# A change to a kernel

A Trainium2 kernel in raw Bass. Each change is traced through the code before it is run; then its result is given, and at the end why.

## The inputs

From the reference program:

~~~python
D_MODEL = 1024
BATCH = 1
SEQ = 1024
DEPTH = 1
DEC_BATCH = 8
DEC_SEQ = 4
PAST_LEN = 2048
PAGE_SIZE = 128
EXPAND = 2
D_MIX = EXPAND * D_MODEL
D_ATTN = D_MIX // 2
D_CONV = D_MIX - D_ATTN
HEAD_DIM = 64
N_HEADS = D_ATTN // HEAD_DIM
N_KV = 2
HPG = N_HEADS // N_KV
D_KV = N_KV * HEAD_DIM
BLK = 64
N_SEL = 16
WINDOW = 512
CMP_HID = 2 * HEAD_DIM
CONV_W = 3
N_BUCKETS = 32
MAX_DIST = 128
Q_BLOCK = 128
EPS = 1e-6
NEG = -1e30
PROJ_SIZES = (D_ATTN, D_KV, D_KV, D_KV, D_KV, D_KV, D_KV, 3 * N_HEADS, D_CONV, D_CONV, D_CONV, D_MIX)
D_IN = sum(PROJ_SIZES)
kernel_name = "hymba_nsa_shortconv_adaln_step"
_drawn_inputs = setup_inputs
def setup_inputs(seed: int = 0) -> dict:
    key = jax.random.key(seed)
    ks = jax.random.split(key, 32)
    n_pages = PAST_LEN // PAGE_SIZE
    n_used = DEC_BATCH * n_pages
    n_pool = n_used + n_used // 4
    win_buf = min(WINDOW, PAST_LEN)
    def nrm(k, shape, s=1.0):
        return s * jax.random.normal(k, shape, jnp.float32)
    page_table = jax.random.permutation(ks[0], n_pool)[:n_used].reshape(DEC_BATCH, n_pages).astype(jnp.int32)
    kv_page = (DEPTH, n_pool, PAGE_SIZE, N_KV, HEAD_DIM)
    kv_win = (DEPTH, DEC_BATCH, win_buf, N_KV, HEAD_DIM)
    return {
        "x_prompt": nrm(ks[1], (BATCH, SEQ, D_MODEL)),
        "x_sample": nrm(ks[2], (DEC_BATCH, DEC_SEQ, D_MODEL)),
        "cache_k_cmp": nrm(ks[3], kv_page),
        "cache_v_cmp": nrm(ks[4], kv_page),
        "cache_k_slc": nrm(ks[5], kv_page),
        "cache_v_slc": nrm(ks[6], kv_page),
        "cache_k_win": nrm(ks[7], kv_win),
        "cache_v_win": nrm(ks[8], kv_win),
        "state_conv": nrm(ks[9], (DEPTH, DEC_BATCH, CONV_W - 1, D_CONV)),
        "page_table": page_table,
        "c_prompt": nrm(ks[10], (BATCH, D_MODEL)),
        "c_sample": nrm(ks[11], (DEC_BATCH, D_MODEL)),
        "ada_w": nrm(ks[12], (DEPTH, D_MODEL, 3 * D_MODEL), 0.5 * D_MODEL ** -0.5),
        "ada_b": nrm(ks[13], (DEPTH, 3 * D_MODEL), 0.02),
        "norm_g": 1.0 + nrm(ks[14], (DEPTH, D_MODEL), 0.02),
        "w_in": nrm(ks[15], (DEPTH, D_MODEL, D_IN), D_MODEL ** -0.5),
        "cmp_pe_k": nrm(ks[16], (DEPTH, BLK, HEAD_DIM), 0.1),
        "cmp_w1_k": nrm(ks[17], (DEPTH, BLK * HEAD_DIM, CMP_HID), (BLK * HEAD_DIM) ** -0.5),
        "cmp_w2_k": nrm(ks[18], (DEPTH, CMP_HID, HEAD_DIM), CMP_HID ** -0.5),
        "cmp_pe_v": nrm(ks[19], (DEPTH, BLK, HEAD_DIM), 0.1),
        "cmp_w1_v": nrm(ks[20], (DEPTH, BLK * HEAD_DIM, CMP_HID), (BLK * HEAD_DIM) ** -0.5),
        "cmp_w2_v": nrm(ks[21], (DEPTH, CMP_HID, HEAD_DIM), CMP_HID ** -0.5),
        "conv_w": nrm(ks[22], (DEPTH, CONV_W, D_CONV), 0.5),
        "w_out": nrm(ks[23], (DEPTH, D_MIX, D_MODEL), D_MIX ** -0.5),
        "rel_bias": nrm(ks[24], (N_BUCKETS, N_HEADS), 0.5),
        "final_g": 1.0 + nrm(ks[25], (D_MODEL,), 0.02),
    }
def setup_inputs(seed=0):
    import zlib
    import numpy as np
    out = dict(_drawn_inputs(seed))
    spreads = {}
    factors = {'cache_k_cmp': 4.714,
     'cache_v_cmp': 3.38,
     'cache_k_slc': 7.066,
     'cache_v_slc': 6.008,
     'cmp_pe_k': 8.0,
     'cmp_pe_v': 8.0,
     'rel_bias': 3.376,
     'final_g': 2.803}
    for name, (base, spread) in spreads.items():
        noise = np.random.default_rng([zlib.crc32(name.encode()), seed]).standard_normal(out[name].shape)
        drawn = base * np.exp(spread * noise) if base else spread * noise
        out[name] = __import__('jax').numpy.asarray(drawn.astype(out[name].dtype))
    for name, factor in factors.items():
        out[name] = (out[name] * factor).astype(out[name].dtype)
    return out
~~~

## The kernel

This version passes the check below. Parts that the changes do not touch are left out, as marked.

~~~python
from contextlib import ExitStack
import concourse.bass as bass
from concourse import mybir
ALU = mybir.AluOpType
ACT = mybir.ActivationFunctionType
AX = mybir.AxisListType
F32 = mybir.dt.float32
F32R = mybir.dt.float32r
I32 = mybir.dt.int32
P = 128
D = 1024
S = 1024
NB, TS = 8, 4
SAMP = NB * TS
TOK = S + SAMP
KC = D // P
NTT = S // P + 1
CH = TOK // 3
PAST, PAGE, WIN, BLK = 2048, 128, 512, 64
NH, NG, HD = 16, 2, 64
HPG = NH // NG
DKV = NG * HD
NPT = 16
NPB = S // BLK
NSB = PAST // BLK
EPS = 1e-6
NEG = -1e30
O_KV = 1024
KV0, KV1 = 3 * DKV, 3 * DKV + 3 * NH
KVW = KV0 + KV1
O_H = O_KV + KVW
O_B, O_C, O_Z = O_H + D, O_H + 2 * D, O_H + 3 * D
C_KC, C_VC, C_KS, C_VS, C_KW, C_VW, C_G = (i * DKV for i in range(7))
CC, HC, BC, ZC, ZA, QQ = range(6)
NK = 6
XR, XW = 255, 384
CB = 2 * P + NPB + 1
# ... lines 38 to 40 left out
def build(nc: "bass.Bass", x_prompt, x_sample, cache_k_cmp, cache_v_cmp, cache_k_slc, cache_v_slc, cache_k_win,
# ... lines 42 to 49 left out
    def sb(name, shape, dt=F32, cx=None):
        return (cx or ctx).enter_context(nc.sbuf_tensor(name, shape, dt))
# ... lines 52 to 55 left out
    def flat(ap, off, dims):
        return bass.AP(ap.tensor, off, [list(x) for x in dims])
    def f32(ap):
        return ap.bitcast(F32)
    with ctx:
        PS = ctx.enter_context(nc.psum_tensor("PS", [P, 8, 512], F32))
# ... lines 62 to 67 left out
        ident = sb("ident", [P, P])
        qs = sb("qs", [P, 8, SAMP])
# ... lines 70 to 79 left out
        vcs = sb("vcs", [NSB, NB, DKV])
        kcp = sb("kcp", [P, NG, 2 * NPB], F32R)
        vcp = sb("vcp", [P, NG, HD])
# ... lines 83 to 85 left out
        kvt = sb("kvt", [P, NTT - 1, KVW], cx=cV)
# ... lines 87 to 98 left out
        rows = sb("rows", [NH, XW], cx=c0)
# ... lines 100 to 134 left out
        gate = sb("gate", [9, D], cx=c2)
        c2.close()
# ... lines 137 to 148 stand in the diff
        pr2 = sb("pr2", [P, 4, S], cx=c4)
        NSEL, NWIN = PAST // P, WIN // P
        kb1 = sb("kb1", [P, NSEL, DKV], cx=c4)
        kwb = [sb(f"kwb{i}", [P, NWIN, DKV], cx=c4) for i in range(2)]
        edge = sb("edge", [P, P], cx=c4)
        edger = sb("edger", [P, P], F32R, c4)
        identr = sb("identr", [P, P], F32R, c4)
        anyc = sb("anyc", [P, 1], cx=c4)
# ... lines 157 to 168 left out
        near = sb("near", [P, NH, 2 * P], cx=c4)
        xq[0] = near[:, :, :].rearrange("p (a b) c -> p a (b c)", a=2)
        sb("apart", [P, 536], cx=c4)
        before = sb("before", [P, NSB, NSB], cx=c4)[0:64, :, :]
# ... lines 173 to 175 left out
        nb = sb("nb", [P, P], cx=c4)
        nbnew = sb("nbnew", [P, 4, SAMP], cx=c4)
# ... lines 178 to 180 left out
        qbd = sb("qbd", [P, NB, 64], cx=c4)
# ... lines 182 to 186 left out
        def weights(j, cx=None):
# ... lines 188 to 195 left out
        SEL, WN = PAST + SAMP, WIN + SAMP
# ... lines 197 to 199 left out
        wtab = sb("wtab", [P, NWIN, P], cx=c5)
# ... lines 201 to 208 left out
        cm = sb("cm", [P, 4, NSB], cx=c5)
# ... lines 210 to 244 left out
        ct_pe, ct_dve, ada_mm, ada_ev, ada_t, ada_col = (sem(n) for n in
# ... lines 246 to 251 left out
        w_hi, w_lo, p2_mm = sem("w_hi"), sem("w_lo"), sem("p2_mm")
        p2_ev = [sem(f"p2_ev{i}") for i in range(2)]
        q_hi, y_rdy, tail_rdy, tail_t, tail_ev = (sem(n) for n in
            ("q_hi", "y_rdy", "tail_rdy", "tail_t", "tail_ev"))
        ych_st, zab_st, q_st = sem("ych_st"), sem("zab_st"), sem("q_st")
        tb_mm, tb_ev, tb_rel = sem("tb_mm"), sem("tb_ev"), sem("tb_rel")
        out_st, xz = sem("out_st"), sem("xz")
        nout = [0]
        idx_ld, idx_a, idx_b, kc_st = sem("idx_ld"), sem("idx_a"), sem("idx_b"), sem("kc_st")
        xq_ld = [sem(f"xq_ld{i}") for i in range(4)]
        xp_ld = [sem(f"xp_ld{i}") for i in range(4)]
        w2_ld, x3_t, x3_mm, pe_rdy, hs_rdy, c3_mm, c3_hi, c3_ev = (sem(n) for n in
            ("w2_ld", "x3_t", "x3_mm", "pe_rdy", "hs_rdy", "c3_mm", "c3_hi", "c3_ev"))
        xe = [sem(f"xe{i}") for i in range(2)]
        c4_ld, kt_t, kt_hi, kt_lo, nr_rdy, sg_rdy, pad0 = (sem(n) for n in
# ... lines 267 to 269 left out
        q_ld = [sem(f"q_ld{i}") for i in range(4)]
        za_ld = [sem(f"za_ld{i}") for i in range(2)]
        mix_st = [sem(f"mix_st{i}") for i in range(2)]
        c5_ld, g_st, gr_ld = sem("c5_ld"), sem("g_st"), sem("gr_ld")
        kg_ld = [sem(f"kg_ld{i}") for i in range(3)]
        vg_ld = [sem(f"vg_ld{i}") for i in range(4)]
        kw_ld = [sem(f"kw_ld{i}") for i in range(3)]
# ... lines 277 to 283 stand in the diff
            sem(n) for n in "c6_ld wo_hi wo_lo m_hi m_lo y_mm y_ev y_sum y_act y_ms y_out y_st".split())
        def early(pq):
            return (range(0), range(0, 3), range(3, 7), range(7, 16))[pq]
        def wo_landed(j):
            x, base = wo_ld[j % 8]
# ... lines 289 to 340 left out
            def link(self, ins):
                self.n += 1
                ins.then_inc(self.s, 1)
                self.eng.wait_ge(self.s, self.n)
# ... lines 345 to 364 left out
        def _(sp):
# ... lines 366 to 381 left out
            sp.dma_start(rowd, bass.AP(rv.tensor, rv.offset, [list(rv.ap[0]), [0, P], [1, XW]])).then_inc(row_st, 16)
            sp.wait_ge(wk_lo, 2)
            sp.wait_ge(row_st, 16)
            sp.wait_ge(tb_ev, 2)
            sp.wait_ge(kv_mm, 2)
            def load_w(j, kind, first):
                n = NK * j + kind
                if not first:
# ... lines 390 to 395 stand in the diff
            sp.dma_start(gate[:, :], flat(ada_b, 2 * D, [(0, 9), (1, D)])).then_inc(c_ld, 16)
            for k in range(4):
                sp.dma_start(gw[k][:, :], ada3[:, k, 2 * D:3 * D]).then_inc(adaw_ld[k], 16)
            for j in range(8):
# ... lines 400 to 430 stand in the diff
                    sp.wait_ge(s_mm, 8 * (u - 3))
                sp.dma_start(f32(qb[u % 4][:, :, :]), flat(f32(qst), 4 * jp * P * S + i * P, [(S, P), (P * S, 4), (1, P)])).then_inc(q_ld[u % 4], 16)
# ... lines 433 to 445 left out
            def load_tables():
# ... lines 447 to 450 left out
                for b2 in range(2):
                    half = slice(64 * b2, 64 * b2 + 64)
# ... lines 453 to 455 left out
                for b in range(NB):
                    half = slice(64 * (b % 2), 64 * (b % 2) + 64)
                    for a in range(3):
                        sp.dma_start(gr[half, b // 2, a:a + 1], flat(gated, TS * b * 3 * NH + NH * a, [(1, NH), (3 * NH, TS), (1, 1)]), allow_slow_non_contiguous=True).then_inc(gr_ld, 16)
                sp.dma_start(before, flat(k_before, 0, [(0, 64), (1, NSB * NSB)])).then_inc(c5_ld, 16)
                sp.dma_start(spread, k_spread.rearrange("p (q c) -> p q c", q=4)).then_inc(c5_ld, 16)
                sp.wait_ge(nbn_rdy, 1)
                for b in range(NB):
                    half = slice(64 * (b % 2), 64 * (b % 2) + 64)
                    sp.dma_start(nbnew[half, b // 2, TS * b:TS * b + TS], flat(rowd, XR, [(P * XW, NH), (XW - 1, TS), (1, TS)])).then_inc(gr_ld, 16)
                for b in range(2):
                    load_kw(b)
            for u in range(3):
                load_q(u)
            load_za(0)
            for u in range(NU):
                jp, i = unit(u)
                if u + 3 < NU:
                    load_q(u + 3)
# ... lines 475 to 558 left out
        def _(po):
# ... lines 560 to 599 left out
            for j in range(8):
# ... lines 601 to 608 left out
                for g in range(2):
                    half = slice(64 * g, 64 * g + 64)
# ... lines 611 to 625 left out
            for e in (0, 1):
                po.wait_ge(p2_ev[e], 24)
            for c in range(2):
                for q in range(4):
                    if 4 * c + q >= 4:
                        po.wait_ge(x3_t, 16 * (4 * c + q - 3))
                    if 4 * c + q >= 2:
                        gather_quarter(c, q)
# ... lines 634 to 647 stand in the diff
            def first(u):
                w, i = 2 * u + 1, unit(u)[1]
                r, n = w % 3, 2 * i + 2
                if u >= 3:
                    po.wait_ge(t_mm, tile0[w - 2])
                    po.memset(prc[r][:, :, 0:NPB], 0.0)
                po.wait_ge(c_rd, u + 1)
                po.tensor_tensor(cs[:, :, 0:n], cs[:, :, 0:n], ext(nm[:, r, 4:8], (0, n)), ALU.subtract).then_inc(mc_rdy, 1)
            def scale(w):
# ... lines 657 to 661 left out
                if w % 2:
                    n = 2 * unit(w // 2)[1] + 2
                    po.wait_ge(r_rdy, factors_of(w) + 1)
                    po.tensor_tensor(prc[r][:, :, 0:n], prc[r][:, :, 0:n], ext(rg[:, r, 4:8], (0, n)), ALU.mult).then_inc(c_pool, 1)
            def gather_k(b):
                if b >= 3:
                    po.wait_ge(t5, keys_turned(b - 3, False))
                po.indirect_dma_start(flat2(kb[b % 3]), None, ksrc, bass.IndirectOffsetOnAxis(idxs[:, b:b + 1], 0)).then_inc(kg_ld[b % 3], 16)
            def gather_v(b):
                if b >= 4:
                    po.wait_ge(o5_mm, b // 2 - 1)
                po.indirect_dma_start(flat2(vb[b % 4]), None, vsrc, bass.IndirectOffsetOnAxis(idxs[:, b:b + 1], 0)).then_inc(vg_ld[b % 4], 16)
            gather_k(0)
            gather_k(1)
            first(0)
            scale(0)
            for w in range(NI):
                if w + 1 < NI:
                    scale(w + 1)
# ... lines 681 to 683 left out
            po.wait_ge(pv_mm, tile0[NI])
# ... lines 685 to 691 stand in the diff
            gather_v(1)
# ... lines 693 to 714 left out
        def _(pe):
# ... lines 716 to 783 left out
            def project(j, kind, first):
# ... lines 785 to 789 left out
                bank = 3 * (kind % 2)
# ... lines 791 to 801 left out
            def tails(j):
# ... lines 803 to 805 left out
                pe.transpose(PS[0:18, 6, 0:P], tail[:, :], ident[:, :]).then_inc(tail_t, 1)
            for j in range(8):
                for kind in range(NK):
# ... lines 809 to 811 left out
                    if j == 1 and kind < 3:
# ... lines 813 to 873 stand in the diff
                if h == 0:
                    pe.wait_ge(q_ld[u % 4], 16 * (u // 4 + 1))
                if score_prior[n] >= 0:
                    pe.wait_ge(e_done, score_prior[n] + 1)
                b0 = score_bank[n]
                q = qb[u % 4][:, h, :]
                kh, kl = (ksh, ksl) if w % 2 == 0 else (kwh, kwl)
                k, parts = keys_of(w)
                a = (i + 1) * P - k
                for c, m in enumerate(parts):
                    masked = w % 2 and i >= 4 and c == 0
                    x = 512 - m if c < len(parts) - 1 else 0
                    pe.matmul(PS[:, b0 + c, x:x + m], q, kh[:, g, a:a + m], start=True, stop=False)
                    ins = pe.matmul(PS[:, b0 + c, x:x + m], q, kl[:, g, a:a + m], start=False, stop=not masked)
                    if masked:
                        ins = pe.matmul(PS[:, b0 + c, x:x + P], identr[:, :], edger[:, :], start=False, stop=True)
                    a += m
                if w % 2 and h == 3:
                    for hh in range(4):
                        c0_ = 384 + 2 * NPB * hh
                        ins = pe.matmul(PS[:, b0 + 1, c0_:c0_ + 2 * NPB], qb[u % 4][:, hh, :], kcp[:, hh // 2, :], start=True, stop=True)
                ins.then_inc(s_mm, 1)
            def turn_p(w, t):
# ... lines 897 to 904 left out
                for h in range(4):
                    cmp_ = w % 2 and t == tiles_of(w) - 1
                    src = prc[w % 3][:, h, :] if cmp_ else pr[w % 3][:, h, t * P:(t + 1) * P]
                    ins = pe.transpose(PS[:, turn_bank(tc), h * P:(h + 1) * P], src, ident[:, :])
                ins.then_inc(t_mm, 1)
            def values(w, t):
# ... lines 911 to 916 left out
                for g in range(NG):
                    if last:
                        v = vcp[:, g, :]
                    elif w % 2:
                        v = kvt[:, max(0, i - 4) + t, C_VW + HD * g:C_VW + HD * g + HD]
                    else:
                        v = kvt[:, t, C_VS + HD * g:C_VS + HD * g + HD]
# ... lines 924 to 934 stand in the diff
                    if w + 2 < NI:
                        scores(w + 2, h)
                    for t in part:
                        turn_p(w, t)
                        held.append((w, t))
# ... lines 940 to 1108 left out
        def _(act):
# ... lines 1110 to 1157 left out
            def ev(j, kind):
                n = NK * j + kind
                src = PS[:, 3 * (kind % 2):3 * (kind % 2) + 3, 0:CH]
# ... lines 1161 to 1183 left out
            for j in range(8):
                for kind in range(NK):
                    if not (j == 7 and kind == NK - 1):
                        jn, kn = (j, kind + 1) if kind + 1 < NK else (j + 1, 0)
                        split(jn, kn, j == 0 and kind == 0)
# ... lines 1189 to 1203 stand in the diff
                    act.wait_ge(c3_mm, 1)
# ... lines 1205 to 1231 stand in the diff
                act.wait_ge(m_rdy, n + 1)
                if h == 0 and w >= 3:
# ... lines 1234 to 1236 left out
                act.activation(pr[r][:, h, 0:k], score_cols(b0, w), ACT.Exp, scale=-1.0, bias=nm[:, r, h:h + 1], accum_out=rsum[:, r, h:h + 1]).then_inc(e_done, 1)
# ... lines 1238 to 1242 left out
            def scale(w, h):
                k, r = keys_of(w)[0], w % 3
                act.wait_ge(r_rdy, factors_of(w))
                ins = act.activation(pr[r][:, h, 0:k], pr[r][:, h, 0:k], ACT.Copy, scale=rg[:, r, h:h + 1])
                if h == 3:
                    ins.then_inc(n_act, 1)
            def copy_p(w, t):
                tc = tile0[w] + t
                act.wait_ge(t_mm, tc + 1)
# ... lines 1252 to 1264 stand in the diff
                for h, part in enumerate(slots(w)):
                    if w % 2 == 0 and h == 1:
# ... lines 1267 to 1358 left out
        def _(dve):
            chain = Chain(dve, dch)
# ... lines 1361 to 1367 left out
            def normed(tt):
                n = rows_of(tile_at(tt))
                one = slice(tt, tt + 1)
                dve.wait_ge(x_act, 2 * tt + 1)
                dve.tensor_scalar(ms[0:n, one], ssq[0:n, one], 1.0 / D, EPS, ALU.mult, ALU.add).then_inc(x_ms, 1)
                dve.wait_ge(x_act, 2 * tt + 2)
                link(dve.reciprocal(rstd[0:n, one], rms[0:n, one]))
                dve.tensor_scalar(xb[tt % 2][0:n, :], xb[tt % 2][0:n, :], rstd[0:n, one], None, ALU.mult).then_inc(x_n, 1)
# ... lines 1376 to 1382 stand in the diff
            dve.wait_ge(ada_mm, KC)
            for c in (2, 3):
# ... lines 1385 to 1387 left out
            link(dve.tensor_tensor(scA[:, :, :], both[:, 8:16, :], ext(scale1[:, :], (0, 9)), ALU.add))
            link(dve.tensor_tensor(scA[:, :, :], scA[:, :, :], ext(vcol[:, :, 9], (0, 9)), ALU.mult))
            dve.tensor_tensor(scB[:, :, :], both[:, 0:8, :], ext(vcol[:, :, 29], (0, 9)), ALU.add).then_inc(ada_col, 1)
            dve.wait_ge(ada_col, 1)
            for tt in range(NTT):
# ... lines 1393 to 1406 left out
                bank = 3 + 2 * (tt % 2)
# ... lines 1408 to 1435 left out
            def ev(j, kind):
# ... lines 1437 to 1468 left out
                elif kind == QQ:
# ... lines 1470 to 1473 left out
                    dve.scalar_tensor_tensor(v(qlo), src, -0.125, f32(v(qhi)), ALU.mult, ALU.subtract).then_inc(p2_ev[1], 1)
# ... lines 1475 to 1478 left out
            for j in range(8):
                for kind in range(NK):
                    if not (j == 7 and kind == NK - 1):
# ... lines 1482 to 1487 stand in the diff
                    for c in range(4):
# ... lines 1489 to 1505 stand in the diff
                    dve.wait_ge(c3_mm, 1)
# ... lines 1507 to 1539 stand in the diff
                dve.wait_ge(s_mm, n + 1)
# ... lines 1541 to 1552 left out
                cols, low = score_cols(b0, w), nm[:, r, h:h + 1]
# ... lines 1554 to 1558 left out
                if both:
# ... lines 1560 to 1564 left out
                    late = cs[:, :, m0:m0 + cb].rearrange("p (g j) n -> p g j n", g=NG)
# ... lines 1566 to 1589 left out
            def gate_o(u):
# ... lines 1591 to 1594 left out
                dve.tensor_tensor(mixs[u % 2][:, :, :], PS[:, 6, 0:2 * P].rearrange("p (j c) -> p j c", j=2), zau[u % 2][:, :, :], ALU.mult).then_inc(r_ev, 1)
            for w in range(2):
# ... lines 1597 to 1605 stand in the diff
                        gate_o(w // 2 - 1)
# ... lines 1607 to 1621 left out
            def wo_low(j):
                dve.wait_ge(wo_hi, j + 1)
                dve.tensor_tensor(wol[j][:, :], wor[j][:, :], f32(woh[j][:, :]), ALU.subtract).then_inc(wo_lo, 1)
            def choose():
                dve.wait_ge(pick_mm, 1)
# ... lines 1627 to 1633 stand in the diff
                link(dve.tensor_reduce(rc5[:, 0, :], cm[:, :, :], AX.X, ALU.add))
                link(dve.reciprocal(rc5[:, 1, :], rc5[:, 0, :]))
                dve.tensor_tensor(pn[:, :, :], cm[:, :, :], ext(rc5[:, 1, :], (0, NSB)), ALU.mult).then_inc(pick_rdy, 1)
                dve.wait_ge(pick_mm, 2)
                link(dve.tensor_copy(imp[0:64, :], PS[0:64, 5, P:P + NSB]))
# ... lines 1639 to 1647 left out
                dve.tensor_scalar(out64[0:64, :], rank[0:64, :], 14.5, NEG, ALU.is_ge, ALU.mult).then_inc(pick_rdy, 1)
                dve.wait_ge(pick_mm, 3)
                link(dve.tensor_copy(bmask[:, :, :].rearrange("p q (n b) -> p (q n) b", b=4), ext(PS[:, 5, 256:256 + P], (0, 4))))
                dve.wait_ge(pad0, 3)
            def pair_rows(pq):
                s, r = s5[pq % 2], pq % 2
# ... lines 1654 to 1664 stand in the diff
                                              top(0), ALU.add, ALU.max, top(0)))
                link(dve.tensor_tensor_reduce(s[:, SEL:SEL + WIN], PS[:, 4, :], wtab[:, :, :].rearrange("p i c -> p (i c)"), 1.0,
                                              top(1), ALU.add, ALU.max, top(1)))
                dve.sem_inc(s5_ev, 1)
                dve.tensor_scalar(n5[:, r, 2:4], n5[:, r, 0:2], -1.0, None, ALU.mult).then_inc(m5, 1)
# ... lines 1670 to 1679 left out
            def gate_rows(pq):
                dve.wait_ge(ot_t, pq + 1)
                for g in range(NG):
                    half = slice(64 * g, 64 * g + 64)
# ... lines 1684 to 1815 left out
~~~

## The check

Each version is built for the chip and then run in the instruction-level simulator with its race detector on. The run must end, and the outputs must be finite and agree with the reference within bounds. A version can fail by a data race, a semaphore race, a deadlock, NaN or inf, wrong values, a read of memory that it has not written, or a refusal by the build. The simulator fills memory that was never written with NaN and refuses most reads of bytes that still belong to an earlier tile. The race detector takes semaphore waits and drains, with what follows from them, as order. Queue order serves between TensorE's matmuls and transposes, except in the row-tile case below; on another engine it does not order a compute instruction's write after an earlier compute instruction's read, whatever the distance. It also counts as data races, when nothing orders them, two engines on one PSUM bank and 32-partition quadrant, reads included; two matmuls from different row tiles of one tiling mode into one bank and quadrant; and two Pool instructions in which different Q7 cores both read or both write the same 16 partitions, the cores being counted from each operand's start partition. A wait on an engine's compute instruction covers its earlier compute instructions. Most reads of SBUF or PSUM bytes last written under another tensor's name are refused, padding included.

## Change 1, to the kernel above

~~~diff
--- before.py
+++ after.py
@@ -137,12 +137,19 @@
         cA.close()
         c3 = ExitStack()
         QT = BLK // 4 * DKV
-        w1 = [sb(f"w1{i}", [P, 32, P], cx=c3) for i in range(2)]
+        sb("apart3", [P, 8192], cx=c3)
         w2 = [sb(f"w2{i}", [P, P], cx=c3) for i in range(2)]
-        xpq = [sb(f"xpq{i}", [P, QT], cx=c3) for i in range(4)]
-        xt = [sb(f"xt{i}", [P, NG, CB], cx=c3) for i in range(2)]
+        w1 = [None, sb("w11", [P, 32, P], cx=c3)]
+        xp4 = [None, sb("xp41", [P, 8, NG, P], cx=c3)]
         hs3 = sb("hs3", [P, NG, CB], cx=c3)
+        sb("apart4", [P, 608], cx=c3)
+        xt = [sb("xt0", [P, 4, NG, CB], cx=c3)]
+        sb("apart8", [P, 360], cx=c3)
         xq = [None] + [sb(f"xq{i}", [P, 2, QT], cx=c3) for i in (1, 2, 3)]
+        xt.append(sb("xt1", [P, 4, NG, CB], cx=c3))
+        sb("apart11", [P, 4136], cx=c3)
+        w1[0] = sb("w10", [P, 32, P], cx=c3)
+        xp4[0] = sb("xp40", [P, 8, NG, P], cx=c3)
         c3.close()
         c4 = ExitStack()
         ksh, ksl, kwh, kwl = (sb(n, [P, NG, S], F32R, c4) for n in ("ksh", "ksl", "kwh", "kwl"))
@@ -277,7 +284,7 @@
         vw_ld = [sem(f"vw_ld{i}") for i in range(4)]
         q5_rdy, nbn_rdy, t5, ev5, ev5d, pick_mm, pick_rdy, e5c, s5_mm, s5_ev, m5, e5, b5_rd, o5_mm, o5_cp, ot_t, mix5_rdy, mix5_st, kn_t, kn_ev = (
             sem(n) for n in ("q5_rdy nbn_rdy t5 ev5 ev5d pick_mm pick_rdy e5c s5_mm s5_ev m5 e5 b5_rd o5_mm o5_cp ot_t mix5_rdy mix5_st kn_t kn_ev".split()))
-        wo_ld = [(x, 128) for x in xp_ld + q_ld]
+        wo_ld = list(zip(xp_ld + q_ld, [384, 384, 64, 64] + [128] * 4))
         mr_ld = [sem(f"mr_ld{i}") for i in range(2)]
         xf_ld = [sem(f"xf_ld{i}") for i in range(2)]
         c6_ld, wo_hi, wo_lo, m_hi, m_lo, y_mm, y_ev, y_sum, y_act, y_ms, y_out, y_st = (
@@ -390,6 +397,16 @@
                     sp.wait_ge(w_lo, n - 1)
                 for at, (c0_, w) in zip((0, 64), wcol(j, kind)):
                     sp.dma_start(wr[kind % 2][:, :, at:at + w], w3[:, :, c0_:c0_ + w]).then_inc(wr_ld[kind % 2], 16 if kind in (QQ, ZA) else 16)
+            def load_w1(c, q):
+                src = (cmp_w1_k, cmp_w1_v)[c].rearrange("l (t p) c -> p (l t) c", p=P)
+                sp.dma_start(w1[c][:, 8 * q:8 * q + 8, :], src[:, 8 * q:8 * q + 8, :]).then_inc(xp_ld[2 + c], 16)
+            def load_rows(c, r):
+                rows_, pe_ = ((p_kc, cmp_pe_k), (p_vc, cmp_pe_v))[c]
+                for g in range(NG):
+                    for e in range(2):
+                        sp.dma_start(xp4[c][32 * r:32 * r + NPB, :, g, 64 * e:64 * e + 64],
+                                     flat(rows_, (2 * r + e) * DKV + HD * g, [(BLK * DKV, NPB), (8 * DKV, 8), (1, HD)])).then_inc(xp_ld[c], 16)
+                    sp.dma_start(xp4[c][32 * r + NPB:32 * r + NPB + 1, :, g, :], flat(pe_, 2 * r * HD, [(0, 1), (8 * HD, 8), (1, P)])).then_inc(xp_ld[c], 16)
             load_w(0, 0, True)
             load_w(0, 1, True)
             sp.wait_ge(kv_mm, 2 * NTT)
@@ -400,31 +417,34 @@
                 for kind in range(NK):
                     if j or kind >= 2:
                         load_w(j, kind, False)
+                    if j == 3 and kind < 4:
+                        if kind == 0:
+                            sp.wait_ge(ada_mm, 2 * KC)
+                            sp.wait_ge(xz, 1)
+                        load_w1(0, kind)
+                    if j == 4 and kind < 4:
+                        if kind == 0:
+                            sp.wait_ge(kc_st, 32)
+                        load_rows(0, kind)
                     if j == 0 and kind >= 2:
                         sp.wait_ge(ada_mm, KC + kind - 1)
                         sp.dma_start(gw[kind - 2][:, :], ada3[:, kind + 2, 2 * D:3 * D]).then_inc(adaw_ld[kind - 2], 16)
             sp.wait_ge(p2_mm, 8 * NK)
-            sp.wait_ge(kc_st, 32)
-            for c, (pe_, w1_, rows_) in enumerate(((cmp_pe_k, cmp_w1_k, p_kc), (cmp_pe_v, cmp_w1_v, p_vc))):
-                for q in range(4):
-                    n, toks = 4 * c + q, slice(16 * q, 16 * q + 16)
-                    if n >= 4:
-                        sp.wait_ge(x3_t, 16 * (n - 3))
-                    sp.dma_start(w1[c][:, 8 * q:8 * q + 8, :], w1_.rearrange("l (t p) c -> p (l t) c", p=P)[:, 8 * q:8 * q + 8, :]).then_inc(xp_ld[q], 16)
-                    if c == 0:
-                        sp.wait_ge(xz, q + 1)
-                    sp.dma_start(xpq[q][0:NPB, :], rows_.rearrange("l b (n t) g d -> (l b n) t (g d)", t=BLK)[:, toks, :]).then_inc(xp_ld[q], 16)
-                    for g in range(NG):
-                        sp.dma_start(xpq[q][NPB:NPB + 1, :].rearrange("p (t c) -> p t c", c=DKV)[:, :, 64 * g:64 * g + 64], pe_[:, toks, :]).then_inc(xp_ld[q], 16)
-                if c == 0:
-                    for a in range(2):
-                        for t, src in zip(w2, (cmp_w2_k, cmp_w2_v)):
-                            sp.dma_start(t[:, 64 * a:64 * a + 64], src.rearrange("l p c -> (l p) c")).then_inc(w2_ld, 16)
+            sp.wait_ge(w_lo, 8 * NK)
+            for t, src in zip(w2, (cmp_w2_k, cmp_w2_v)):
+                for a in range(2):
+                    sp.dma_start(t[:, 64 * a:64 * a + 64], src.rearrange("l p c -> (l p) c")).then_inc(w2_ld, 16)
+            sp.dma_start(edge[:, :], k_edge).then_inc(c4_ld, 16)
+            sp.dma_start(anyc[:, :], k_any).then_inc(c4_ld, 16)
+            sp.wait_ge(x3_t, 16)
+            for q in range(4):
+                load_w1(1, q)
+            sp.wait_ge(xz, 2)
+            for r in range(4):
+                load_rows(1, r)
             sp.wait_ge(x3_t, 80)
             sp.dma_start(near[:, :, :], flat(rowd, P - 1, [(XW - 1, P), (P * XW, NH), (1, 2 * P)])).then_inc(c4_ld, 16)
-            sp.wait_ge(c3_mm, 2)
-            sp.dma_start(edge[:, :], k_edge).then_inc(c4_ld, 16)
-            sp.dma_start(anyc[:, :], k_any).then_inc(c4_ld, 16)
+            sp.wait_ge(x3_t, 128)
             def load_q(u):
                 jp, i = unit(u)
                 if u >= 4:
@@ -634,14 +654,14 @@
             for q in range(4):
                 po.wait_ge(xq_ld[q], 2 * 32)
             po.memset(vcp[:, :, :], 0.0).then_inc(pad0, 1)
-            po.wait_ge(c3_mm, 2)
+            po.wait_ge(x3_t, 128)
             for r in range(3):
                 ins = po.memset(prc[r][:, :, :], 0.0)
             ins.then_inc(pad0, 1)
             po.wait_ge(sg_rdy, 2)
             po.dma_start(gated, sg[0:SAMP, 8, :]).then_inc(g_st, 16)
             po.wait_ge(g_st, 32)
-            po.memset(nbnew[:, :, :], NEG).then_inc(nbn_rdy, 1)
+            po.memset(nbnew[:, :, :], -NEG).then_inc(nbn_rdy, 1)
             ksrc = cache_k_slc.rearrange("l n (e t) g d -> (l n e) (t g d)", e=8)
             vsrc = cache_v_slc.rearrange("l n (e t) g d -> (l n e) (t g d)", e=8)
             flat2 = lambda t: t[:, :, :].rearrange("p i c -> p (i c)")
@@ -685,7 +705,7 @@
             gather_k(2)
             po.wait_ge(c5_ld, 16 * 11)
             chain.link(po.memset(wtab[:, :, :], 0.0))
-            chain.link(po.tensor_tensor(wtab[:, :, 96:128], wtab[:, :, 96:128], nb[:, :].rearrange("p (c i) -> p i c", i=NWIN), ALU.add))
+            chain.link(po.tensor_tensor(wtab[:, :, 96:128], wtab[:, :, 96:128], nb[:, :].rearrange("p (c i) -> p i c", i=NWIN), ALU.subtract))
             po.tensor_tensor(wtab[:, :, 0], wtab[:, :, 0], wedge[:, :], ALU.add).then_inc(pad0, 1)
             gather_k(3)
             gather_v(0)
@@ -813,61 +833,69 @@
                         gates(kind + 5)
                     if kind == ZC:
                         tails(j)
-            for e in (0, 1):
-                pe.wait_ge(p2_ev[e], 24)
+            pe.wait_ge(p2_ev[0], 24)
             pe.wait_ge(tail_ev, 8)
-            for c in range(2):
-                def turn(t):
-                    q = t // 16
-                    if t % 16 == 0:
-                        pe.wait_ge(xq_ld[q], 32 * (c + 1))
-                        pe.wait_ge(xp_ld[q], 64 * (c + 1))
-                    n = 64 * c + t
-                    if n >= 4:
-                        pe.wait_ge(xe[t % 2], n // 2 - 1)
-                    col = slice(t % 16 * DKV, (t % 16 + 1) * DKV)
-                    pe.transpose(PS[:, t % 4, 0:P], xq[q][:, 0, col], ident[:, :])
-                    pe.transpose(PS[:, t % 4, P:2 * P], xq[q][:, 1, col], ident[:, :])
-                    pe.transpose(PS[:, t % 4, 2 * P:3 * P], xpq[q][:, col], ident[:, :]).then_inc(x3_t, 1)
-                def pair(m):
-                    for e in (0, 1):
-                        pe.wait_ge(xe[e], 32 * c + m + 1)
+            def turn(c, t):
+                q, n = t // 16, 64 * c + t
+                if t % 16 == 0:
+                    pe.wait_ge(xq_ld[q], 32 * (c + 1))
+                if t == 0:
+                    pe.wait_ge(xp_ld[c], 384)
+                if n == 3:
+                    pe.wait_ge(p2_ev[1], 24)
+                if n >= 4:
+                    pe.wait_ge(xe[t % 2], n // 2 - 1)
+                col = slice(t % 16 * DKV, (t % 16 + 1) * DKV)
+                if t % 8 == 0:
                     for g in range(NG):
-                        ins = pe.matmul(PS[:, 4 + g, 0:CB], w1[c][:, m, :], xt[m % 2][:, g, :], start=(m == 0), stop=(m == 31))
-                    ins.then_inc(x3_mm, 1)
-                turn(0)
-                turn(1)
-                for m in range(32):
-                    if m < 31:
-                        turn(2 * m + 2)
-                        turn(2 * m + 3)
-                    pair(m)
-                pe.wait_ge(w2_ld, 64)
-                pe.wait_ge(hs_rdy, c + 1)
-                if c == 0:
-                    for g in range(NG):
-                        pe.matmul(PS[64 * g:64 * g + 64, 6, 0:2 * P], w2[c][:, 0:64], hs3[:, g, 0:2 * P], start=True, stop=True)
-                    for g in range(NG):
-                        ins = pe.matmul(PS[:, 7, NPB * g:NPB * g + NPB], w2[c][:, :], hs3[:, g, 2 * P:2 * P + NPB], start=True, stop=True)
-                    ins.then_inc(c3_mm, 1)
-                else:
+                        pe.transpose(PS[:, 0, 2 * P + P * g:3 * P + P * g], xp4[c][:, t // 8, g, :], ident[:, :])
+                pe.transpose(PS[:, t % 4, 0:P], xq[q][:, 0, col], ident[:, :])
+                pe.transpose(PS[:, t % 4, P:2 * P], xq[q][:, 1, col], ident[:, :]).then_inc(x3_t, 1)
+            def pair(c, m):
+                for e in (0, 1):
+                    pe.wait_ge(xe[e], 32 * c + m + 1)
+                for g in range(NG):
+                    ins = pe.matmul(PS[:, 4 + g, 0:CB], w1[c][:, m, :], xt[m // 4 % 2][:, m % 4, g, :], start=(m == 0), stop=(m == 31))
+                ins.then_inc(x3_mm, 1)
+            def turn_keys(f):
+                if f >= 2:
+                    pe.wait_ge(kt_lo, 4 * (f - 1))
+                if f == 3:
                     pe.wait_ge(c3_ev, 2)
-                    for b in range(NB):
-                        for g in range(NG):
-                            pe.matmul(PS[0:NSB, 6 + b // 4, (b % 4) * P + 64 * g:(b % 4) * P + 64 * g + 64], hs3[:, g, NSB * b:NSB * b + NSB], w2[c][:, 0:64], start=True, stop=True)
-                    for g in range(NG):
-                        ins = pe.matmul(PS[0:NPB, 4, 64 * g:64 * g + 64], hs3[:, g, 2 * P:2 * P + NPB], w2[c][:, 0:64], start=True, stop=True)
-                    ins.then_inc(c3_mm, 1)
-            pe.wait_ge(xe[0], 64)
-            pe.wait_ge(xe[1], 64)
-            for a, col in enumerate((C_KS, C_KW)):
-                if a:
-                    pe.wait_ge(c3_ev, 4)
-                    pe.wait_ge(c3_hi, 2)
-                for half in range(2):
-                    for q in range(4):
-                        ins = pe.transpose(PS[:, 4 * a + half, q * P:(q + 1) * P], kvt[:, 4 * half + q, col:col + DKV], ident[:, :])
-                    ins.then_inc(kt_t, 1)
+                    pe.wait_ge(c3_hi, 1)
+                a, half = f // 2, f % 2
+                col = (C_KS, C_KW)[a]
+                for q in range(4):
+                    ins = pe.transpose(PS[:, 6 + f % 2, q * P:(q + 1) * P], kvt[:, 4 * half + q, col:col + DKV], ident[:, :])
+                ins.then_inc(kt_t, 1)
+            turn(0, 0)
+            turn(0, 1)
+            pe.wait_ge(xp_ld[2], 64)
+            for m in range(32):
+                if m in (1, 9, 17):
+                    turn_keys(m // 8)
+                if m < 31:
+                    turn(0, 2 * m + 2)
+                    turn(0, 2 * m + 3)
+                pair(0, m)
+            turn(1, 0)
+            turn(1, 1)
+            pe.wait_ge(w2_ld, 64)
+            pe.wait_ge(kt_lo, 12)
+            pe.wait_ge(hs_rdy, 1)
+            for g in range(NG):
+                pe.matmul(PS[64 * g:64 * g + 64, 6, 0:2 * P], w2[0][:, 0:64], hs3[:, g, 0:2 * P], start=True, stop=True)
+            for g in range(NG):
+                ins = pe.matmul(PS[:, 7, NPB * g:NPB * g + NPB], w2[0][:, :], hs3[:, g, 2 * P:2 * P + NPB], start=True, stop=True)
+            ins.then_inc(c3_mm, 1)
+            pe.wait_ge(xp_ld[3], 64)
+            for m in range(32):
+                if m == 5:
+                    turn_keys(3)
+                if m < 31:
+                    turn(1, 2 * m + 2)
+                    turn(1, 2 * m + 3)
+                pair(1, m)
             def scores(w, h):
                 u, n, g = w // 2, 4 * w + h, h // 2
                 i = unit(u)[1]
@@ -924,11 +952,20 @@
                     ins = pe.matmul(PS[64 * g:64 * g + 64, 6, 0:2 * P], v, pt[tc % NPT5][:, 2 * g:2 * g + 2, :].rearrange("p j c -> p (j c)"), start=first, stop=last)
                 ins.then_inc(pv_mm, 1)
             pe.wait_ge(nr_rdy, 2)
-            for w in range(2):
-                pe.wait_ge(kt_hi, 2 * w + 2)
-                pe.wait_ge(kt_lo, 2 * w + 2)
-                for h in range(4):
-                    scores(w, h)
+            pe.wait_ge(kt_lo, 16)
+            for h in range(4):
+                scores(0, h)
+            pe.wait_ge(hs_rdy, 2)
+            for b in range(NB):
+                for g in range(NG):
+                    pe.matmul(PS[0:NSB, 6 + b // 4, (b % 4) * P + 64 * g:(b % 4) * P + 64 * g + 64], hs3[:, g, NSB * b:NSB * b + NSB], w2[1][:, 0:64], start=True, stop=True)
+            for g in range(NG):
+                ins = pe.matmul(PS[0:NPB, 4, 64 * g:64 * g + 64], hs3[:, g, 2 * P:2 * P + NPB], w2[1][:, 0:64], start=True, stop=True)
+            ins.then_inc(c3_mm, 1)
+            for h in range(4):
+                scores(1, h)
+            pe.wait_ge(c3_ev, 4)
+            pe.wait_ge(c3_hi, 2)
             held = []
             for w in range(NI):
                 for h, part in enumerate(slots(w)):
@@ -1189,15 +1226,11 @@
                     ev(j, kind)
             act.activation(sg[:, 0:8, :], kvt[:, 0:8, C_G:C_G + 3 * NH], ACT.Sigmoid).then_inc(sg_rdy, 1)
             act.activation(sg[0:SAMP, 8, :], kvs[0:SAMP, C_G:C_G + 3 * NH], ACT.Sigmoid).then_inc(sg_rdy, 1)
-            for c in range(2):
-                for m in range(32):
-                    act.wait_ge(x3_t, 64 * c + 2 * m + 2)
-                    if 32 * c + m >= 2:
-                        act.wait_ge(x3_mm, 32 * c + m - 1)
-                    bank = (2 * m + 1) % 4
-                    for g in range(NG):
-                        ins = act.activation(xt[m % 2][64:128, g, :], PS[64 * g:64 * g + 64, bank, 0:CB], ACT.Copy)
-                    ins.then_inc(xe[1], 1)
+            def key_high(f, k):
+                a, half, g, r = f // 2, f % 2, k // 2, k % 2
+                act.wait_ge(kt_t, f + 1)
+                act.activation((ksh, kwh)[a][64 * r:64 * r + 64, g, 512 * half:512 * half + 512], PS[64 * g:64 * g + 64, 6 + f % 2, :], ACT.Copy).then_inc(kt_hi, 1)
+            def hidden(c):
                 act.wait_ge(pe_rdy, c + 1)
                 act.wait_ge(x3_mm, 32 * (c + 1))
                 if c:
@@ -1205,27 +1238,30 @@
                 for g in range(NG):
                     ins = act.activation(hs3[:, g, :], PS[:, 4 + g, 0:CB], ACT.Silu, bias=pebias[:, c:c + 1])
                 ins.then_inc(hs_rdy, 1)
+            for c in range(2):
+                for m in range(32):
+                    n = 32 * c + m
+                    act.wait_ge(x3_t, 2 * n + 2)
+                    if n == 4:
+                        act.wait_ge(q_st, 16 * 32)
+                        act.wait_ge(out_st, nout[0])
+                    if n >= 8:
+                        act.wait_ge(x3_mm, n - 7)
+                    for g in range(NG):
+                        ins = act.activation(xt[m // 4 % 2][64:128, m % 4, g, 0:2 * P], PS[64 * g:64 * g + 64, (2 * m + 1) % 4, 0:2 * P], ACT.Copy)
+                    ins.then_inc(xe[1], 1)
+                    if c == 0 and m % 2 and 2 <= m < 26:
+                        key_high((m - 3) // 8, (m - 3) // 2 % 4)
+                    if c == 0 and m == 28:
+                        act.wait_ge(c4_ld, 32)
+                        act.activation(identr[:, :], ident[:, :], ACT.Copy).then_inc(nr_rdy, 1)
+                        act.activation(edger[:, :], edge[:, :], ACT.Copy, scale=-1.0).then_inc(nr_rdy, 1)
+                    if c == 1 and m % 2 and 6 <= m < 14:
+                        key_high(3, (m - 7) // 2)
+                hidden(c)
                 if c == 0:
                     act.wait_ge(c3_mm, 1)
                     act.activation(kcp[:, :, 0:NPB], PS[:, 7, 0:2 * NPB].rearrange("p (g n) -> p g n", g=NG), ACT.Copy).then_inc(c3_hi, 1)
-                else:
-                    act.wait_ge(c3_mm, 2)
-                    act.wait_ge(pad0, 1)
-                    act.activation(vcp[0:NPB, :, 0:64], PS[0:NPB, 4, 0:P].rearrange("p (g d) -> p g d", g=NG), ACT.Copy).then_inc(c3_hi, 1)
-            act.wait_ge(c3_mm, 2)
-            act.wait_ge(c4_ld, 48)
-            four_heads = near[:, :, :].rearrange("p (g j) c -> p g j c", g=NG)
-            act.activation(identr[:, :], ident[:, :], ACT.Copy).then_inc(nr_rdy, 1)
-            act.activation(edger[:, :], edge[:, :], ACT.Copy, scale=-1.0).then_inc(nr_rdy, 1)
-            act.activation(four_heads[:, :, 0:2, :], four_heads[:, :, 0:2, :], ACT.Copy, scale=-1.0).then_inc(nr_rdy, 1)
-            def keys_high(a):
-                kh = (ksh, kwh)[a]
-                for half in range(2):
-                    act.wait_ge(kt_t, 2 * a + half + 1)
-                    for g in range(NG):
-                        for r in range(2):
-                            ins = act.activation(kh[64 * r:64 * r + 64, g, 512 * half:512 * half + 512], PS[64 * g:64 * g + 64, 4 * a + half, :], ACT.Copy)
-                    ins.then_inc(kt_hi, 1)
             def exps(w, h):
                 n, u = 4 * w + h, w // 2
                 i = unit(u)[1]
@@ -1252,13 +1288,13 @@
                 if tc >= NPT5:
                     act.wait_ge(pv_mm, tc - NPT5 + 1)
                 act.activation(pt[tc % NPT5][:, :, :], PS[:, turn_bank(tc), :].rearrange("p (h c) -> p h c", h=4), ACT.Copy).then_inc(pt_act, 1)
-            keys_high(0)
             for w in range(2):
                 for h in range(4):
                     exps(w, h)
                 if w == 0:
-                    keys_high(1)
-                    act.activation(four_heads[:, :, 2:8, :], four_heads[:, :, 2:8, :], ACT.Copy, scale=-1.0).then_inc(nr_rdy, 1)
+                    act.wait_ge(c3_mm, 2)
+                    act.wait_ge(pad0, 1)
+                    act.activation(vcp[0:NPB, :, 0:64], PS[0:NPB, 4, 0:P].rearrange("p (g d) -> p g d", g=NG), ACT.Copy).then_inc(c3_hi, 1)
             scale(0, 2)
             scale(0, 3)
             for w in range(NI):
@@ -1376,7 +1412,7 @@
             normed(0)
             normed(1)
             dve.wait_ge(tb_mm, 1)
-            dve.tensor_copy(rows[:, :], PS[0:NH, 7, 0:XW]).then_inc(tb_ev, 1)
+            dve.tensor_scalar(rows[:, :], PS[0:NH, 7, 0:XW], -1.0, None, ALU.mult).then_inc(tb_ev, 1)
             dve.tensor_copy(tcmp[:, :, :], PS[:, 7, XW:XW + 64].rearrange("p (m h) -> p m h", m=4)).then_inc(tb_ev, 1)
             dve.wait_ge(wk_hi, 1)
             dve.tensor_tensor(wkl[0][:, :, :], wkr[0][:, :, :], f32(wkh[0][:, :, :]), ALU.subtract).then_inc(wk_lo, 1)
@@ -1482,6 +1518,9 @@
                         jn, kn = (j, kind + 1) if kind + 1 < NK else (j + 1, 0)
                         split(jn, kn, j == 0 and kind == 0)
                     ev(j, kind)
+                if j == 2:
+                    dve.wait_ge(g_st, 16)
+                    dve.memset(xp4[0][:, :, :, :], 0.0).then_inc(xz, 1)
                 if j == 1:
                     dve.wait_ge(ada_mm, 2 * KC)
                     dve.wait_ge(c_ld, 48)
@@ -1489,17 +1528,45 @@
                         at = slice(256 * c, 256 * c + 256)
                         dve.tensor_tensor(gate[:, at], PS[32 * c:32 * c + 9, 7, 0:256], gate[:, at], ALU.add).then_inc(ada_ev, 1)
             dve.wait_ge(p2_mm, 8 * NK)
-            for q in range(4):
-                dve.memset(xpq[q][:, :], 0.0).then_inc(xz, 1)
+            dve.memset(xp4[1][:, :, :, :], 0.0).then_inc(xz, 1)
+            def key_low(f, k):
+                a, half, g, r = f // 2, f % 2, k // 2, k % 2
+                rr, cols = slice(64 * r, 64 * r + 64), slice(512 * half, 512 * half + 512)
+                kh, kl = ((ksh, ksl), (kwh, kwl))[a]
+                dve.wait_ge(kt_hi, 4 * f + 4)
+                dve.tensor_tensor(kl[rr, g, cols], PS[64 * g:64 * g + 64, 6 + f % 2, :], f32(kh[rr, g, cols]), ALU.subtract).then_inc(kt_lo, 1)
             for c in range(2):
                 for m in range(32):
-                    dve.wait_ge(x3_t, 64 * c + 2 * m + 1)
-                    if 32 * c + m >= 2:
-                        dve.wait_ge(x3_mm, 32 * c + m - 1)
-                    bank = (2 * m) % 4
+                    n = 32 * c + m
+                    dve.wait_ge(x3_t, 2 * n + 1)
+                    if n == 4:
+                        dve.wait_ge(q_st, 16 * 32)
+                        dve.wait_ge(out_st, nout[0])
+                    if n >= 8:
+                        dve.wait_ge(x3_mm, n - 7)
+                    if m % 4 == 0:
+                        if n >= 8:
+                            dve.wait_ge(x3_mm, n - 4)
+                        dve.tensor_copy(xt[m // 4 % 2][:, :, :, 2 * P:CB].rearrange("p r g b -> p g r b"),
+                                        PS[:, 0, 2 * P:4 * P].rearrange("p (g r b) -> p g r b", g=NG, b=32)[:, :, :, 0:NPB + 1])
                     for g in range(NG):
-                        ins = dve.tensor_copy(xt[m % 2][0:64, g, :], PS[64 * g:64 * g + 64, bank, 0:CB])
+                        ins = dve.tensor_copy(xt[m // 4 % 2][0:64, m % 4, g, 0:2 * P], PS[64 * g:64 * g + 64, (2 * m) % 4, 0:2 * P])
                     ins.then_inc(xe[0], 1)
+                    if c == 0 and m % 2 and m >= 11:
+                        if m < 31:
+                            key_low((m - 11) // 8, (m - 11) // 2 % 4)
+                        else:
+                            key_low(2, 2)
+                            key_low(2, 3)
+                    if c == 1 and m % 2 and 15 <= m < 23:
+                        key_low(3, (m - 15) // 2)
+                    if c == 1 and m == 24:
+                        link(dve.memset(qbd[:, :, :], 0.0))
+                        for g in range(NG):
+                            half = slice(64 * g, 64 * g + 64)
+                            ins = dve.tensor_copy(qbd[half, :, 32 * g:32 * g + 32].rearrange("p b (j t) -> p b j t", t=TS),
+                                                  qs[half, :, :].rearrange("p j (b t) -> p b j t", t=TS))
+                        ins.then_inc(q5_rdy, 1)
                 dve.wait_ge(x3_mm, 32 * (c + 1))
                 dve.tensor_copy(pebias[:, c:c + 1], PS[:, 4, CB - 1:CB]).then_inc(pe_rdy, 1)
                 if c == 0:
@@ -1507,33 +1574,9 @@
                     dve.wait_ge(c3_hi, 1)
                     dve.tensor_copy(kcs[:, :], PS[:, 6, 0:2 * P]).then_inc(c3_ev, 1)
                     dve.tensor_tensor(kcp[:, :, NPB:2 * NPB], PS[:, 7, 0:2 * NPB].rearrange("p (g n) -> p g n", g=NG), f32(kcp[:, :, 0:NPB]), ALU.subtract).then_inc(c3_ev, 1)
-                else:
-                    dve.wait_ge(c3_mm, 2)
-                    dve.wait_ge(c3_hi, 2)
-                    for q in range(2):
-                        dve.tensor_copy(vcs[:, 4 * q:4 * q + 4, :], PS[0:NSB, 6 + q, :].rearrange("p (b c) -> p b c", c=DKV)).then_inc(c3_ev, 1)
-            dve.wait_ge(c3_mm, 2)
             dve.wait_ge(c4_ld, 48)
             dve.wait_ge(pad0, 2)
             dve.wait_ge(sg_rdy, 2)
-            def keys_low(a):
-                kh, kl = ((ksh, ksl), (kwh, kwl))[a]
-                for half in range(2):
-                    dve.wait_ge(kt_hi, 2 * a + half + 1)
-                    cols = slice(512 * half, 512 * half + 512)
-                    for g in range(NG):
-                        for r in range(2):
-                            rr = slice(64 * r, 64 * r + 64)
-                            ins = dve.tensor_tensor(kl[rr, g, cols], PS[64 * g:64 * g + 64, 4 * a + half, :], f32(kh[rr, g, cols]), ALU.subtract)
-                    ins.then_inc(kt_lo, 1)
-            dve.wait_ge(nr_rdy, 3)
-            keys_low(0)
-            link(dve.memset(qbd[:, :, :], 0.0))
-            for g in range(NG):
-                half = slice(64 * g, 64 * g + 64)
-                ins = dve.tensor_copy(qbd[half, :, 32 * g:32 * g + 32].rearrange("p b (j t) -> p b j t", t=TS),
-                                      qs[half, :, :].rearrange("p j (b t) -> p b j t", t=TS))
-            ins.then_inc(q5_rdy, 1)
             def maxima(w, h):
                 n, u = 4 * w + h, w // 2
                 i = unit(u)[1]
@@ -1597,9 +1640,11 @@
                 for h in range(4):
                     maxima(w, h)
                 if w == 0:
-                    keys_low(1)
                     factors(0)
-                    dve.wait_ge(nr_rdy, 4)
+                    dve.wait_ge(c3_mm, 2)
+                    dve.wait_ge(c3_hi, 2)
+                    for q in range(2):
+                        dve.tensor_copy(vcs[:, 4 * q:4 * q + 4, :], PS[0:NSB, 6 + q, :].rearrange("p (b c) -> p b c", c=DKV)).then_inc(c3_ev, 1)
             for w in range(NI):
                 for h, part in enumerate(slots(w)):
                     if h == 1 and w % 2 == 0 and w:
@@ -1627,7 +1672,7 @@
                 link(dve.tensor_copy(cm[:, :, :], PS[:, 5, 0:P].rearrange("p (q n) -> p q n", q=4)))
                 dve.sem_inc(b5_rd, 1)
                 v = nbc[:, :]
-                link(dve.tensor_tensor(cm[:, :, 30:32], cm[:, :, 30:32], bass.AP(v.tensor, v.offset, [list(v.ap[0]), [0, 4], [1, 2]]), ALU.add))
+                link(dve.tensor_tensor(cm[:, :, 30:32], cm[:, :, 30:32], bass.AP(v.tensor, v.offset, [list(v.ap[0]), [0, 4], [1, 2]]), ALU.subtract))
                 link(dve.tensor_reduce(rc5[:, 0, :], cm[:, :, :], AX.X, ALU.max))
                 dve.tensor_tensor(cm[:, :, :], cm[:, :, :], ext(rc5[:, 0, :], (0, NSB)), ALU.subtract).then_inc(pick_rdy, 1)
                 dve.wait_ge(e5c, 1)
@@ -1654,11 +1699,11 @@
                 top = lambda a: n5[:, r, a:a + 1]
                 m = bmask[:, pq, :]
                 dve.wait_ge(s5_mm, pq + 1)
-                link(dve.tensor_tensor_reduce(s[:, PAST:SEL], PS[:, 5, 0:SAMP], nbnew[:, pq, :], 1.0, -3.0e38, ALU.add, ALU.max, top(0)))
-                link(dve.tensor_tensor_reduce(s[:, SEL + WIN:SEL + WN], PS[:, 5, SAMP:2 * SAMP], nbnew[:, pq, :], 1.0, -3.0e38, ALU.add, ALU.max, top(1)))
+                link(dve.tensor_tensor_reduce(s[:, PAST:SEL], PS[:, 5, 0:SAMP], nbnew[:, pq, :], 1.0, -3.0e38, ALU.subtract, ALU.max, top(0)))
+                link(dve.tensor_tensor_reduce(s[:, SEL + WIN:SEL + WN], PS[:, 5, SAMP:2 * SAMP], nbnew[:, pq, :], 1.0, -3.0e38, ALU.subtract, ALU.max, top(1)))
                 dve.sem_inc(b5_rd, 1)
                 late = PS[:, 0:4, :].rearrange("p k (i c) -> p (k i) c", c=P)[:, :, 120:128]
-                link(dve.tensor_tensor(late, late, nb[:, :].rearrange("p (c i) -> p i c", i=NSEL), ALU.add))
+                link(dve.tensor_tensor(late, late, nb[:, :].rearrange("p (c i) -> p i c", i=NSEL), ALU.subtract))
                 link(dve.tensor_tensor_reduce(s[:, 0:PAST].rearrange("p (i c) -> p i c", i=NSEL),
                                               PS[:, 0:4, :].rearrange("p k (i c) -> p (k i) c", c=P),
                                               bass.AP(m.tensor, m.offset, [list(m.ap[0]), [0, NSEL], [1, P]]), 1.0,
~~~

### Trace

1. Hunks in order.
- c3 layout: `apart3`, `w2`, `w11`, `xp41`, `hs3`, `apart4`, `xt0`, `apart8`, `xq1..3`, `xt1`, `apart11`, `w10`, `xp40`.
- `wo_ld` thresholds become 384, 384, 64, 64, then 128 four times.
- SP: `load_w1` and `load_rows`, partly moved into the projection loop; `edge`/`anyc` earlier; `c3_mm` 2 becomes `x3_t` 128.
- Pool: the same replacement of the wait; `nbnew` and `wtab` signs.
- PE: `turn`, `pair` and `turn_keys` (banks 6 and 7); the last c=1 products move after `scores(0)`.
- ACT: `key_high`, `hidden`, `identr`/`edger` inside the loop; the `near` negation is gone; the `vcp` copy is later.
- DVE: negated `rows`, `xp4` memsets, `key_low`, `qbd`, later `vcs`, `ALU.subtract` for the bias.

2. Load counts. One `load_rows` issues, per g, 2 row DMAs and 1 positional DMA: 6 DMAs. Four r give 24, and 24*16 = 384, as in `pe.wait_ge(xp_ld[c], 384)`. `load_w1` gives 4*16 = 64 on `xp_ld[2 + c]`. The new `wo_ld` bases equal these totals, so the counts close.

3. Do the packed prompt rows hold the right tokens? Row 32r+b, slot i, column 64e+d holds token 8i+2r+e of block b. At t%8==0 the transpose of slot t//8 puts (e,d) on partitions and 32r+b on columns. DVE takes `(g r b)` with columns 0:17 into `xt[m//4%2][:, r, g, 256:273]`. With m = 4i+r the tokens are 2m and 2m+1. The positional row starts at 2*r*HD, steps 8*HD and runs 128 elements, which is the same pair. Correct.

4. PSUM banks in the turning loop. n=4 rewrites bank 0 after `xe[0]` >= 1; the DVE copy of columns 256:512 precedes that increment. n=8 waits for 3, so m=2, the last reader of bank 0, is done. n=64 waits for 31, which covers m=30. n=3 is the first use of bank 3 and waits `p2_ev[1]` 24; banks 4 and 5 follow it. Closed.

5. `xt` reuse. At n=8 DVE waits x3_mm 4 before writing all four prompt slots of buffer 0, last used by pairs 0 to 3. At n=9 the sample slot needs pair 1, and n-7 = 2 covers it. n=32 waits 28, again enough. PE reaches pair(n-5) without needing xe from step n, so no cycle arises.

6. Can key turning deadlock? f=0 is turned at m=1; ACT copies it at m=3,5,7,9, and DVE at m=11,13,15,17. PE at m=17 wants kt_lo 4 before turns 36 and 37. DVE step 17 needs x3_t 35, and 36 are already issued, so it reaches 4. f=1 uses PE m=9, ACT 11..17, DVE 19..25. f=2 uses PE 17, ACT 19..25, DVE 27, 29 and twice at 31, giving kt_lo 12. PE waits for 12 before writing banks 6 and 7 with the c=0 products. f=3 waits c3_ev 2 and c3_hi 1, then uses bank 7; kt_lo ends at 16. No cycle.

7. `xz`: DVE posts 1 after j=2, and SP waits for it after issuing load_w(3,0), which is the split that DVE needs in j=2, kind 5. The second xz needs only `p2_mm`. SP's loads close.

8. `c4_ld` 32 at ACT m=28: only `edge` and `anyc` can have contributed, since `near` needs x3_t 80, and PE reaches turn(1,15) only after ACT steps beyond m=28. `identr` and `edger` account for nr_rdy 2. No ambiguity.

9. Bias signs: `rows` is stored negated, as `near` used to be after its ACT negation. `nbnew` is filled with -NEG and subtracted; `wtab`, `late` and `cm` subtract too. For the printed uses the signs agree.

10. Now the overlay of c3 and c4, which both start at the same address. Bytes from that start:
- c3: `apart3` 0 to 32768; `w2` two times 512, to 33792; `w11` 16384 bytes, to 50176; `xp41` 8192, to 58368; `hs3` 2184, to 60552; `apart4` 2432, to about 63000.
- c4: `ksh, ksl, kwh, kwl` 4*8192 = 32768; `pr2` 16384, to 49152; `kb1` 8192, to 57344; `kwb0`, `kwb1` to 61440; `edge` to 61952; `edger` to 62464; `identr` to 62976; `anyc` to 62980.

The keys fall in `apart3`, and `edge` through `anyc` in `apart4`, so their early writes are harmless. `pr2` covers `w2` and most of `w11`. Its use is `pr[2]` by name; the first such exponentials follow scores(2), which PE issues after the last c=1 product. Closed.

11. `kb1` occupies 49152 to 57344. `w1[1][:, m, :]` starts at 33792 + 512*m, so m=30 starts at 49152 and m=31 ends at 50176. Both lie inside `kb1`. Who writes `kb1`, and after what? Pool runs `po.wait_ge(x3_t, 128)`, the `prc` memsets, `po.wait_ge(sg_rdy, 2)`, the gate store with `g_st` 32, the `nbnew` memset, then `gather_k(0)` and `gather_k(1)`. For b < 3, `gather_k` adds no wait. The list `kb` is built in left-out lines, but the name gives `kb[1]`, written by `gather_k(1)`.

12. Does x3_t 128 cover the readers? The increment number 128 belongs to turn(1,63). PE's loop issues `turn(1, 2 * m + 2)` and `turn(1, 2 * m + 3)` before `pair(1, m)`. At m=30 these are turns 62 and 63, then pair(1,30); at m=31 only pair(1,31). Both pairs read `w1[1]`, at exactly the overlapped chunks, after the counted instruction. A wait on an engine's compute instruction covers none of that engine's later ones. Before the change, `c3_mm` 2 came after all pairs.

13. Could another Pool wait order them? `sg_rdy` comes from two ACT sigmoids issued before the turning loop. `g_st` 32 is reached by Pool's own store and an earlier one. The `prc` memsets and the `nbnew` memset wait for nothing of PE beyond x3_t 128. The index loads precede. No printed wait names `x3_mm`, `hs_rdy` or `c3_mm` 2 before the gather. By the Trainium skill's DMA page, the completion semaphore is the ordering an author has, and SDMA engines themselves wait on no semaphore, so the gather may land while the pairs stream weights. The access stays unordered.

14. Other places. SP's `load_q(0)` has the same x3_t 128 wait, but `qb`'s place is left out. The banks of scores(0) and scores(1) beside banks 4, 6 and 7 rest on `score_bank`, also left out. Neither adds to the verdict.

15. Weighing: arithmetic, signs, counts and the key pipeline hold. The one fault met on printed lines is Pool's gather into `kb1` against PE's reads of `w11` in pair(1,30) and pair(1,31), 1024 bytes per partition, unordered on every schedule. A detector that works from waits should report it even if the timing spares the values. The forecast is a data race; the remaining doubt is the left-out assignment of `kb1` within `kb`.

Verdict before the run: it fails with a data race (chance of passing: 12 in 100).

### Result

The version failed with a data race.

~~~text
RaceCondition: Single-core race (core 0)
WRITE(zau0) without proper synchronization with prior op READ(xt1) which is PE instruction #4478, but this WRITE is only synchronized with PE instructions through #4477. The current op is SDMA packets on HWDGE queue of SP (qSPDynamicHW) engines 0,1,2,3,4,5,6,7,8,9,10,11,12,13,14,15 (#157 on engine 0).
Prior Instruction I-6346 :  PE Matmult wait:S[xe1]>=63 out=[dt.float32@PS_set+2048:[[4096, 128], [1, 273]]] in=[dt.float32@xt1_set+1092:[[2184, 128], [1, 273]], dt.float32@w11_set+3840:[[4096, 128], [1, 128]]] start_tensor_calc=False stop_tensor_calc=False tile_size=(128, 128) tile_position=(0, 0) 
Current Instruction I-279 :  SP DMACopy out=[dt.float32@zau0_set:[[256, 128], [128, 2], [1, 128]]] in=[dt.float32@z_attn_silu_set:[[1056, 128], [135168, 2], [1, 128]]] queue=qSPDynamicHW mode=Copy oob_is_err=True cce_op=AluOpType.bypass single_packet=False ant_dge_precooked=True  update:S[za_ld0]+=16
~~~

## Trying a fix

PE #4478 reads `xt1` at element 1092, slot 2, and `w11` at 3840 = 30*128: it is `pair(1, 30)`, group 0. SP's DMA into `zau0` is `load_za(0)`, ordered only through PE #4477, the transpose ending `turn(1, 63)`, which makes `x3_t` 128. The loop issues that turn before `pair(1, 30)` and `pair(1, 31)`, as step 12 found for Pool. The change set this off by replacing SP's and Pool's `c3_mm` 2 with `x3_t` 128. A repair must cover the last pair: `x3_mm` 64. SP cannot take back `c3_mm` 2: those products now follow `scores(0)`, which waits for `q_ld` from SP's later `load_q(0)`. Pool's wait has the same slip, likely exposing `w11` to the gather into `kb1`, so both waits change.

~~~diff
--- before.py
+++ after.py
@@ -445,5 +445,5 @@
             sp.wait_ge(x3_t, 80)
             sp.dma_start(near[:, :, :], flat(rowd, P - 1, [(XW - 1, P), (P * XW, NH), (1, 2 * P)])).then_inc(c4_ld, 16)
-            sp.wait_ge(x3_t, 128)
+            sp.wait_ge(x3_mm, 64)
             def load_q(u):
                 jp, i = unit(u)
@@ -655,5 +655,5 @@
                 po.wait_ge(xq_ld[q], 2 * 32)
             po.memset(vcp[:, :, :], 0.0).then_inc(pad0, 1)
-            po.wait_ge(x3_t, 128)
+            po.wait_ge(x3_mm, 64)
             for r in range(3):
                 ins = po.memset(prc[r][:, :, :], 0.0)
~~~

Each `pair` increments `x3_mm` once on its last matmul, so 64 covers every read of `xt` and `w1`. Of SP's and Pool's loads the pairs need only those issued before the new waits, so neither wait should deadlock. The products still read `hs3` and `w2[1]` later; `hs3` lies under `kwb0` and `kwb1`, whose loads depend on a left-out place of `load_tables`. That place and the left-out score banks could hide a second race. Chance of passing: 77 in 100.

The patched version passed the check.

The run confirms that `x3_mm` 64 on both queues satisfies the checker; the patched version was not run on a chip. The patch cures the fault and keeps the change. It gives up the overlap of `load_q(0)` to `load_q(2)` and the `prc` memsets with pairs 30 and 31; whether those loads and memsets need the later wait rests on left-out placements. No run tested Pool's hunk alone, and its gather's target rests on the left-out list `kb`.

## Why change 1 failed

The deciding rule, from the check and the message, is that a wait on an engine's compute instruction covers, of that engine's compute instructions, only that one and its earlier ones. Before the change, `c3_mm` 2 protected these lines: the last c=1 products posted it after every pair. The Trainium skill's overview calls unsynchronised access to the same memory a real hazard, so a chip could read overwritten operands too; that is not run.

The trace in hindsight. The forecast of a data race was right, and step 12 decided it. The reported access is SP's `load_za(0)`, while the trace named Pool's gather.

Step 14 is incomplete: of the SP loads behind the same wait it considered only `load_q(0)`. Its "Neither adds to the verdict" speaks only of the two places that it names. Step 15 rests on the same omission when it ranks the Pool gather as the one fault met.

Steps 11 and 15 take `kb[1]` to be `kb1` from left-out lines, and no message names that race. The patched version orders the gather after the pairs, and `load_q(0)` too, so its pass does not show whether either needed it.

To carry over. When a wait on a stage's end is replaced by one on an earlier stage of a software-pipelined loop, list that engine's instructions issued after the counted increment, and check every later access, on each waiting queue, that conflicts with their reads or writes and that no other wait orders.
